# A change to a kernel

A Trainium2 kernel in raw Bass. Each change is traced through the code before it is run; then its result is given, and at the end why.

## The inputs

From the reference program:

~~~python
D_MODEL = 2048
BATCH = 1
SEQ = 256
DEPTH = 1
N_MIXERS = 2
N_META = 16
CONV_WIDTH = 31
HEAD_DIM = 64
N_HEADS = D_MODEL // HEAD_DIM
N_KV_HEADS = N_HEADS // 8
GROUP = N_HEADS // N_KV_HEADS
WINDOW = 128
BLOCK = 128
N_BUCKETS = 32
MAX_DISTANCE = 128
D_FF = ((8 * D_MODEL + 3 * 256 - 1) // (3 * 256)) * 256
QKV_WIDTH = (N_HEADS + 2 * N_KV_HEADS) * HEAD_DIM
RMS_EPS = 1e-6
LN_EPS = 1e-5
NEG_INF = -1e30
CHUNK = 64
FOX_HEADS = 8
FOX_HEAD_DIM = 128
FOX_WIDTH = FOX_HEADS * FOX_HEAD_DIM
Q_BLOCK = 128
FORGET_BIAS_INIT = 3.0
POOL_WINDOWS = (2, 4, 8, 16)
POOL_GROUPS = len(POOL_WINDOWS)
POOL_WIDTH = 1024
POOL_GROUP_DIM = POOL_WIDTH // POOL_GROUPS
N_BRANCHES = 2
IN_SPLITS = (
    FOX_WIDTH,
    2 * FOX_WIDTH,
    3 * FOX_WIDTH,
    3 * FOX_WIDTH + FOX_HEADS,
    3 * FOX_WIDTH + FOX_HEADS + POOL_WIDTH,
)
IN_COLS = 3 * FOX_WIDTH + FOX_HEADS + POOL_WIDTH + N_BRANCHES * D_MODEL
PEER_HEADS = 8
PEER_KEYS = 128
PEER_EXPERTS = PEER_KEYS * PEER_KEYS
def setup_inputs(seed=0):
    out = dict(first_inputs(seed))
    for name, value in second_inputs(seed + 1).items():
        if name != "x":
            out[name + "_2"] = value
    return out
def setup_inputs(seed=0):
    import zlib
    import numpy as np
    out = dict(_drawn_inputs(seed))
    spreads = {}
    factors = {'norm_ffn_post': 3.568,
     'norm1_g_2': 5.072,
     'q_norm_g_2': 8.0,
     'k_norm_g_2': 22.011,
     'pool_scale_2': 17.574,
     'norm2_g_2': 30.344}
    for name, (base, spread) in spreads.items():
        noise = np.random.default_rng([zlib.crc32(name.encode()), seed]).standard_normal(out[name].shape)
        drawn = base * np.exp(spread * noise) if base else spread * noise
        out[name] = jnp.asarray(drawn.astype(out[name].dtype))
    for name, factor in factors.items():
        out[name] = (out[name] * factor).astype(out[name].dtype)
    return out
~~~

## The kernel

This version passes the check below. Parts that the changes do not touch are left out, as marked.

~~~python
from contextlib import ExitStack, contextmanager
import numpy as np
import concourse.bass as bass
from concourse import mybir
D = 2048
T, META = 256, 16
TT = T // 128
KT = D // 128
L = META + T
FF = 5632
TAPS = 31
HEADS, HD = 8, 128
# ... lines 13 to 15 left out
PH, TOPK, NKEYS = 8, 16, 128
SLOTS = PH * TOPK
DENSE = 32
RMS_EPS, LN_EPS = 1e-6, 1e-5
# ... lines 20 to 33 left out
def per_round(**signals):
    full, empty = signals.pop("full", {}), signals.pop("empty", {})
    out = dict(signals)
    out.update({f"full{b}": k for b, k in full.items()})
    out.update({f"empty{b}": k for b, k in empty.items()})
    if "used" in out:
        out["split"] = out["hi"] = out["used"]
        out["quad"] = out["used"] // 4
    return out
def each(banks, k=1):
    return {b: k for b in banks}
PER_ROUND = {
    "norm0": dict(per_round(ssq=1, ms=1, root=1, rstd=1, xs=2, xs_late=1, full=each(BANKS8),
                            empty={**each(BANKS8), 0: 2}), used=1),
    "w_in": dict(per_round(used=8, conv=4, empty=each(BANKS8)), split=0, hi=0),
    "unsplit": per_round(split=-1, hi=-1),
    "ln": per_round(root=1, ln=7, silu=7, silu_hi=4, act=4, full=each((0, 1)), empty=each((0, 1))),
    "w_out": per_round(used=4, full={0: 1}, empty=each((0, 1))),
    "post": per_round(ssq=2, ms=2, root=2, rstd=1, xs=4, xs_late=4, res=8, evac=8, full=each(BANKS8), empty=each(BANKS8)),
# ... lines 53 to 59 stand in the diff
    "softmax": per_round(negmax=1, exp=1, prob=2),
    "pin": per_round(used=4, full=each((0, 1, 2)), empty=each(range(4))),
    "pool": per_round(mixed=4, evac=8, full=each(range(4, 8), 2), empty=each(range(4, 8), 2)),
    "heads": per_round(evac=2, full=each(range(4)), empty=each(range(4))),
    "merge": per_round(used=12, part=4, full=each((0, 1, 2, 4, 5, 6), 2), empty=each(BANKS8, 2)),
    "gates_0": per_round(used=4, full=each((0, 1, 2)), empty=each(range(4))),
    "gates_1": per_round(used=4, full=each((4, 5, 6)), empty=each(range(4, 8))),
    "branches": per_round(used=4, part=4, full=each((0, 1, 2, 4, 5, 6)), empty=each(BANKS8)),
# ... lines 68 to 100 left out
class Counts:
    def __init__(self):
        self.base, self.low = {}, {}
    def after(self, key, k):
        base = self.base.get(key, 0)
        assert isinstance(base, int) or self.low.get(key, 0) + k > 0, (key, k)
        return base + k
    @contextmanager
    def rounds(self, engine, stage, times=1, **own):
        per = {**PER_ROUND[stage], **own}
        start, low = dict(self.base), dict(self.low)
        if times == 1:
            yield 0
            start, low = self.base, self.low
        else:
            with engine.Fori(0, times) as i:
                self.base = {**start, **{key: start.get(key, 0) + i * k for key, k in per.items()}}
                yield i
        self.base = {**start, **{key: start.get(key, 0) + times * k for key, k in per.items()}}
        self.low = {**low, **{key: low.get(key, 0) + times * k for key, k in per.items()}}
    def past(self, stage, times=1):
        for key, k in PER_ROUND[stage].items():
            self.base[key] = self.base.get(key, 0) + times * k
            self.low[key] = self.low.get(key, 0) + times * k
def wait(engine, semaphore, value):
    if not (isinstance(value, int) and value <= 0):
        engine.wait_ge(semaphore, value)
def two_layers(nc, stream, dense_u, columns, x, meta, b_out, g_mix_post, g_ffn_post, g_norm2, w_forget,
# ... lines 129 to 131 left out
    K = 1024
    at = (nc.sbuf_base + 63) // 64 * 64
    names = set()
    def place(name, shape, offset, dt=f32):
        assert name not in names
        names.add(name)
        return nc.alloc_sbuf_tensor_at(name, shape, dt, offset=offset)
# ... lines 139 to 148 left out
    ones = keep("s_ones", [128, 128])
# ... lines 150 to 160 left out
    fg = keep("s_forget", [128, 6, TT * HEADS])
# ... lines 162 to 171 left out
    a_hi = keep("s_a_hi", [128, KT, L], f32r)
    a_lo = keep("s_a_lo", [128, KT, L], f32r)
    S = at
# ... lines 175 to 196 left out
    h_hi = place("s_h_hi", [128, 4, T], S + 38 * K, f32r)
    h_lo = place("s_h_lo", [128, 4, T], S + 42 * K, f32r)
    qk = place("s_qk", [128, 2 * HEADS, T], S + 0)
# ... lines 200 to 207 stand in the diff
    at_hi = place("s_at_hi", [128, HEADS, T], S + 61 * K, f32r)
    at_lo = place("s_at_lo", [128, HEADS, T], S + 69 * K, f32r)
    bias_t = place("s_bias_t", [128, 2, 384], S + 61 * K)
# ... lines 211 to 215 left out
    merged = place("s_merged", [128, KT, T], S + 0)
# ... lines 217 to 223 left out
    ROUTES, GROUPS = TT * PH, TOPK // BATCH
# ... lines 225 to 273 left out
    with ExitStack() as ctx:
        bank = [ctx.enter_context(nc.psum_tensor(f"bank{b}", [128, 512], f32)) for b in range(8)]
        def sem(name):
            return ctx.enter_context(nc.semaphore(name))
# ... lines 278 to 280 left out
        xs_late_ready = sem("xs_late_ready")
        panel_used = sem("panel_used")
        bank_full = [sem(f"bank_full{b}") for b in range(8)]
        bank_empty = [sem(f"bank_empty{b}") for b in range(8)]
# ... lines 285 to 294 left out
        root_ready = sem("root_ready")
# ... lines 296 to 301 left out
        silu_ready, silu_hi = sem("silu_ready"), sem("silu_hi")
        act_ready = sem("act_ready")
        hhi_ready, hlo_ready = sem("hhi_ready"), sem("hlo_ready")
# ... lines 305 to 311 stand in the diff
        merged_hi, xn_ready = sem("merged_hi"), sem("xn_ready")
        iota_ready = sem("iota_ready")
        xnt_ready, res_taken = sem("xnt_ready"), sem("res_taken")
# ... lines 315 to 357 left out
        def _(pool):
            n = Counts()
            pool.memset(ident[:, :], 0.0).then_inc(pool_step, 1)
            pool.memset(ones[:, :], 1.0).then_inc(pool_step, 1)
            pool.memset(tri_ones[:, :], 1.0).then_inc(pool_step, 1)
            pool.memset(causal[:, :], 0.0).then_inc(pool_step, 1)
            pool.iota(inv_count_i[:, :], pattern=[[1, 16]], base=1, channel_multiplier=0).then_inc(pool_step, 1)
            pool.memset(a_lo[:, :, T:L].bitcast(f32), 0.0).then_inc(pool_step, 1)
            n.base["pool_step"] = 6
            pool.wait_ge(pool_step, n.base["pool_step"])
            pool.affine_select(out=ident[:, :], in_=ident[:, :], compare_op=ALU.not_equal, fill=1.0,
                               base=0, pattern=[[-1, 128]], channel_multiplier=1).then_inc(const_ready, 1)
            pool.affine_select(out=tri_ones[:, :], in_=tri_ones[:, :], compare_op=ALU.is_ge, fill=0.0,
                               base=0, pattern=[[1, 256]], channel_multiplier=-1).then_inc(const_ready, 1)
            pool.affine_select(out=causal[:, :], in_=causal[:, :], compare_op=ALU.is_ge, fill=MASKED,
                               base=0, pattern=[[-1, 128]], channel_multiplier=1).then_inc(const_ready, 1)
# ... lines 374 to 378 left out
            def step(ins):
                ins.then_inc(pool_step, 1)
                n.base["pool_step"] += 1
# ... lines 382 to 388 stand in the diff
            link(pool.memset(pin[:, :, 0:PADP], 0.0))
            for g, w in enumerate(POOL_WINDOWS):
                src, s = pin[:, 2 * g:2 * g + 2, :], 1
# ... lines 392 to 403 left out
                pool.tensor_tensor(some, some, own[:, :, PADP:], ALU.subtract).then_inc(mixed_ready, 1)
            pool.wait_ge(act_ready, 4 + 4)
            pool.dma_start(g2_row[:, :], g_norm2.partition_broadcast(128)).then_inc(late_loaded, 16)
            pool.dma_start(keys_sb[:, :, :], keys).then_inc(late_loaded, 16)
            pool.iota(iota_i[:, :], pattern=[[1, NKEYS]], base=0, channel_multiplier=0).then_inc(iota_ready, 1)
# ... lines 409 to 412 left out
            def gather_u(k):
# ... lines 414 to 417 left out
                wait(pool, dot_ready, k + 1 - NU)
# ... lines 419 to 421 left out
            def gather_v(k):
# ... lines 423 to 430 left out
                wait(pool, v_used, (k - NV) // 4 + 1)
# ... lines 432 to 440 left out
        def _(act):
            n = Counts()
            def col(name, k):
                return cols[:, COL[name] + k:COL[name] + k + 1]
            def split_hi(c):
                s = (c + 1) % 4
                act.wait_ge(raw_loaded[s], n.after("quad", (c + 1) // 4 + 1) * 16)
                act.wait_ge(panel_used, n.after("used", c))
                act.activation(w_hi[s % 2][:, :], raw[s][:, :], ACT.Copy).then_inc(hi_ready, 1)
# ... lines 450 to 452 left out
            def root(k, width=TT):
                act.wait_ge(ms_ready, n.after("ms", k))
                act.activation(stat[:, 4:4 + width], stat[:, 4:4 + width], ACT.Sqrt).then_inc(root_ready, 1)
            def mean_root(k):
                act.wait_ge(ms_ready, n.after("ms", k))
                act.activation(stat[:, 4:4 + TT], stat[:, 0:TT], ACT.Sqrt, scale=1.0 / D, bias=stat[:, 8:9]).then_inc(root_ready, 1)
            def early_root():
                act.activation(stat[:, 10:11], stat[:, 10:11], ACT.Sqrt)
            def transposed_hi(gain):
                for b in range(4):
                    for t in range(TT):
                        act.wait_ge(bank_full[4 * t + b], n.after(f"full{4 * t + b}", 1))
                        where = slice(t * 128, (t + 1) * 128)
                        if not gain:
                            act.activation(a_hi[:, 4 * b:4 * b + 4, where], four_tiles(4 * t + b), ACT.Copy).then_inc(evac_hi, 1)
# ... lines 468 to 472 left out
            with n.rounds(act, "norm0"):
# ... lines 474 to 484 left out
                act.activation(xs0[:, 0, :], xres[:, 0, :], ACT.Copy, scale=stat[:, 4:5]).then_inc(xs_ready, 1)
                act.activation(meta_sb[:, :], meta_sb[:, :], ACT.Copy, scale=stat[0:META, 6:7]).then_inc(xs_ready, 1)
# ... lines 487 to 503 left out
            act.activation(shift[:, :], bank[2][:, 0:T], ACT.Copy, scale=1.0 / 256).then_inc(shift_ready, 1)
# ... lines 505 to 507 left out
            def conv_squared(first, last):
                act.wait_ge(conv_ready, last)
                act.activation(sq[:, first:last, :], cvo[:, first:last, :], ACT.Square).then_inc(square_ready, 1)
# ... lines 511 to 514 left out
            for s in (2, 3):
                act.wait_ge(raw_loaded[s], n.after("quad", 1) * 16)
                act.activation(w_hi[s % 2][:, :], raw[s][:, :], ACT.Copy).then_inc(hi_ready, 1)
# ... lines 518 to 520 left out
            with n.rounds(act, "ln"):
                act.wait_ge(bank_empty[1], n.after("empty1", 1))
                act.activation(rstd[:, :], rstd[:, :], ACT.Sqrt, bias=stat[:, 9:10]).then_inc(root_ready, 1)
                for m in range(7):
                    some = slice(m, m + 1) if m < 4 else slice(4 * (m - 3), 4 * (m - 2))
                    act.wait_ge(ln_ready, n.after("ln", m + 1))
# ... lines 527 to 529 left out
                    if m > 4:
                        act.wait_ge(silu_ready, n.after("silu", m + 1))
                        act.activation(a_hi[:, some, 0:T], sq[:, some, :], ACT.Copy).then_inc(silu_hi, 1)
                for g in range(2):
                    some = slice(4 * g, 4 * g + 4)
                    act.activation(a_hi[:, some, 0:T], sq[:, some, :], ACT.Copy).then_inc(silu_hi, 1)
# ... lines 536 to 549 left out
            def post(gain):
# ... lines 551 to 559 left out
                for c in range(4):
                    part = slice(c * 512, (c + 1) * 512)
                    act.activation(xs[:, 0, part], xres[:, 0, part], ACT.Copy, scale=stat[:, 4:5]).then_inc(xs_ready, 1)
# ... lines 563 to 565 left out
            def ffn(first):
                for blk in range(2):
# ... lines 568 to 581 left out
                    for j in range(2):
                        b = c0 + 2 + j
                        act.wait_ge(bank_empty[b], n.after(f"empty{b}", 1))
                        act.activation(h_hi[:, 2 * blk + j, :], hf[:, 2 * blk + j, :], ACT.Copy).then_inc(hhi_ready, 1)
# ... lines 586 to 600 left out
            def copies_out(i, dst, offset):
                for j in range(4):
                    if j < 3:
                        act.wait_ge(bank_full[j], n.after(f"full{j}", 1))
                    else:
                        act.wait_ge(panel_used, n.after("used", 4))
                    act.activation(dst[:, bass.ds(i * 4 + j, 1), offset:offset + T].rearrange("p a t -> p (a t)"),
# ... lines 608 to 622 stand in the diff
                    act.activation(fg[:, 1, :], fg[:, 0, :], ACT.Abs).then_inc(z_step, 1)
                    act.wait_ge(z_step, n.after("z_step", 1))
# ... lines 625 to 647 stand in the diff
                        split_hi(c)
                    for t in range(TT):
                        if t == 0:
# ... lines 651 to 653 left out
                        act.activation(vrow[:, t, r * 512:(r + 1) * 512], bank[4 + t][:, :], ACT.Copy).then_inc(bank_empty[4 + t], 1)
# ... lines 655 to 665 left out
            def pooled(half):
                for j in range(4 * half, 4 * half + 4):
                    b = 4 + j % 4
                    act.wait_ge(bank_full[b], n.after(f"full{b}", half + 1))
                    act.activation(po_hi[:, j, :], bank[b][:, 0:T], ACT.Copy, scale=col("pool_scale", j)).then_inc(evac_hi, 1)
            def gates_0(i):
                for j in range(4):
                    if j < 3:
                        act.wait_ge(bank_full[j], n.after(f"full{j}", 1))
                    else:
                        act.wait_ge(panel_used, n.after("used", 4))
                    act.activation(merged[:, bass.ds(i * 4 + j, 1), :].rearrange("p a t -> p (a t)"), bank[j][:, 0:T], ACT.Sigmoid)\
                        .then_inc(bank_empty[j], 1)
            def gates_1():
                wait(act, part_ready, n.after("part", 0))
# ... lines 681 to 697 left out
            with n.rounds(act, "gates_1"):
                for r in range(HEADS // 2):
                    with n.rounds(act, "heads"):
                        for e in range(2):
                            act.wait_ge(bank_full[e], n.after(f"full{e}", 1))
                            act.activation(pts[:, e, :], bank[e][:, 0:384], ACT.Copy).then_inc(bank_empty[e], 1)
                        split_hi(r)
                        for e in range(2):
                            act.wait_ge(bank_full[2 + e], n.after(f"full{2 + e}", 1))
                            act.activation(at_hi[:, 2 * r + e, :], bank[2 + e][:, 0:T], ACT.Copy).then_inc(evac_hi, 1)
                gates_1()
# ... lines 709 to 730 stand in the diff
                    ins = chunk_squared(xres, xs, t, i, 8)
                return ins
            for i in range(4):
                with n.rounds(act, "w_out_2"):
                    for c in range(4):
                        split_hi(c)
# ... lines 737 to 778 left out
            def spreads(g):
                act.wait_ge(hid_ready, g + 1)
                wait(act, v_used, g + 1 - NW)
# ... lines 782 to 793 left out
            def slots_transposed(t):
                act.wait_ge(bank_full[6 + t], slots_full[t])
                act.activation(slots_t[t][:, :], bank[6 + t][:, 0:3 * SLOTS], ACT.Copy).then_inc(bank_empty[6 + t], 1)
            slots_full = [n.after(f"full{6 + t}", 1) for t in range(TT)]
            def one_keys(f):
# ... lines 799 to 801 left out
                wait(act, one_key_used, f - 1)
# ... lines 803 to 806 left out
                four = one_key[:, f % 2 * 4 * NKEYS:(f % 2 + 1) * 4 * NKEYS]
                act.wait_ge(distance_ready, f + 1)
                act.activation(four, four, ACT.Relu, scale=-1.0, bias=1.0).then_inc(one_key_ready, 1)
# ... lines 810 to 827 left out
        def _(dve):
            n = Counts()
            def col(name, k):
                return cols[:, COL[name] + k:COL[name] + k + 1]
            def step(ins):
                ins.then_inc(dve_step, 1)
                n.base["dve_step"] = n.base.get("dve_step", 0) + 1
            def settled(back=0):
                dve.wait_ge(dve_step, n.base["dve_step"] - back)
            def link(ins):
                step(ins)
                settled()
            def split_lo(c):
                s = (c + 1) % 4
                dve.wait_ge(hi_ready, n.after("hi", c + 1))
                dve.tensor_tensor(w_lo[s % 2][:, :], raw[s][:, :], w_hi[s % 2][:, :].bitcast(f32), ALU.subtract)\
                    .then_inc(split_ready, 1)
# ... lines 845 to 855 left out
            def transposed_lo(gain, b):
                for t in range(TT):
                    dve.wait_ge(evac_hi, n.after("evac", 2 * b + t + 1))
                    where = slice(t * 128, (t + 1) * 128)
                    if not gain:
                        four = slice(4 * b, 4 * b + 4), where
# ... lines 862 to 943 left out
            with n.rounds(dve, "ln"):
# ... lines 945 to 952 left out
                dve.wait_ge(root_ready, n.after("root", 1))
# ... lines 954 to 969 left out
            for i in range(4):
                with n.rounds(dve, "w_out"):
# ... lines 972 to 974 left out
                    for t in range(TT):
# ... lines 976 to 980 left out
                        dve.tensor_tensor(yrow[:, t, part], bank[t][:, :], bout_row[:, part], ALU.add).then_inc(bank_empty[t], 1)
# ... lines 982 to 984 left out
            def post(row, gain):
# ... lines 986 to 992 left out
                dve.wait_ge(root_ready, n.after("root", 1))
# ... lines 994 to 998 left out
                for c in range(4):
                    part = slice(c * 512, (c + 1) * 512)
                    for t in range(TT):
                        dve.scalar_tensor_tensor(xres[:, t, part], gained[:, t, part], stat[:, 4 + t:5 + t], xres[:, t, part],
                                                 ALU.mult, ALU.add).then_inc(res_ready, 1)
# ... lines 1004 to 1006 left out
                for c in range(4):
                    part = slice(c * 512, (c + 1) * 512)
                    dve.tensor_scalar(xs[:, 1, part], xres[:, 1, part], stat[:, 5:6], None, ALU.mult).then_inc(xs_late_ready, 1)
# ... lines 1010 to 1017 left out
            def ffn(first, last=False):
                for blk in range(2):
# ... lines 1020 to 1023 left out
                    for j in range(2):
# ... lines 1025 to 1032 left out
                        dve.tensor_tensor(h_lo[:, f, :], hf[:, f, :], h_hi[:, f, :].bitcast(f32), ALU.subtract).then_inc(hlo_ready, 1)
                for c in range(8, 11 if last else 12):
                    split_lo(c)
                for b in range(8):
# ... lines 1037 to 1044 left out
                    else:
                        dve.tensor_tensor(dst, dst, bank[b][:, :], ALU.add).then_inc(bank_empty[b], 1)
            with n.rounds(dve, "ffn"):
                ffn(True)
            with n.rounds(dve, "ffn", FF // 512 - 2):
                ffn(False)
            with n.rounds(dve, "ffn"):
                ffn(False, True)
            for b in range(8):
                dve.wait_ge(bank_empty[b], n.after(f"empty{b}", 0))
            with n.rounds(dve, "post"):
# ... lines 1056 to 1067 stand in the diff
                        dve.wait_ge(bank_full[6 + t], n.after(f"full{6 + t}", 1))
                        dve.tensor_tensor(fg[:, 0, t * HEADS:(t + 1) * HEADS], bank[6 + t][:, 0:HEADS], fb[:, :], ALU.add)\
                            .then_inc(bank_empty[6 + t], 1)
                    dve.wait_ge(z_ln, n.after("z_ln", 1))
                    link(dve.tensor_scalar(fg[:, 3, :], fg[:, 1, :], 1.0, None, ALU.add))
                    step(dve.reciprocal(fg[:, 4, :], fg[:, 3, :]))
                    link(dve.tensor_scalar(fg[:, 5, :], fg[:, 3, :], -1.0, None, ALU.add))
                    link(dve.tensor_tensor(fg[:, 5, :], fg[:, 1, :], fg[:, 5, :], ALU.subtract))
                    link(dve.tensor_tensor(fg[:, 5, :], fg[:, 5, :], fg[:, 4, :], ALU.mult))
# ... lines 1077 to 1107 stand in the diff
                dve.tensor_copy(cq[:, :], bank[6][:, 0:TT * HEADS]).then_inc(bank_empty[6], 1)
                dve.wait_ge(bank_empty[6], n.after("empty6", 1))
            def scores(r):
                with n.rounds(dve, "score"):
                    for e in range(2):
# ... lines 1113 to 1116 left out
                        dve.tensor_scalar(bias_t[:, e, 128:384], bank[e][:, 0:256], -1.0, cq[:, HEADS + h:HEADS + h + 1],
                                          ALU.mult, ALU.add).then_inc(bank_empty[e], 1)
# ... lines 1119 to 1122 left out
                        dve.scalar_tensor_tensor(lg1[:, h, :], bank[2 + e][:, 128:384], HD ** -0.5, bias_t[:, e, 128:384],
                                                 ALU.mult, ALU.add).then_inc(bank_empty[2 + e], 1)
# ... lines 1125 to 1135 left out
            with n.rounds(dve, "v"):
# ... lines 1137 to 1141 left out
                dve.wait_ge(bank_empty[3], n.after("empty3", 0))
                link(dve.tensor_tensor(lg0[:, :, :], lg0[:, :, :], mask, ALU.add))
                step(dve.tensor_reduce(negmax[:, 0:HEADS], lg0[:, :, :], AX.X, ALU.max))
                split_lo(3)
                link(dve.tensor_tensor(lg1[:, :, 128:256], lg1[:, :, 128:256], mask, ALU.add))
                link(dve.tensor_reduce(negmax[:, HEADS:2 * HEADS], lg1[:, :, :], AX.X, ALU.max))
                dve.tensor_scalar(negmax[:, :], negmax[:, :], -1.0, None, ALU.mult).then_inc(negmax_ready, 1)
            def pooled(half):
                for j in range(4 * half, 4 * half + 4):
                    b = 4 + j % 4
# ... lines 1152 to 1162 stand in the diff
                    else:
                        dve.wait_ge(panel_used, n.after("used", 2))
                    dve.wait_ge(bank_empty[j], n.after(f"empty{j}", 0))
# ... lines 1166 to 1171 stand in the diff
                    else:
                        dve.wait_ge(panel_used, n.after("used", 4))
                    dve.wait_ge(bank_empty[4 + j], n.after(f"empty{4 + j}", 0))
                    dve.tensor_tensor(gate1[:, j, :], gate1[:, j, :], bank[4 + j][:, 0:T], ALU.mult).then_inc(bank_empty[4 + j], 1)
                for j in range(4):
                    dve.wait_ge(bank_empty[4 + j], n.after(f"empty{4 + j}", 1))
                    dve.tensor_tensor(merged_tile(j), merged_tile(j), gate1[:, j, :], ALU.add).then_inc(part_ready, 1)
                dve.wait_ge(part_ready, n.after("part", 4))
# ... lines 1180 to 1194 left out
            with n.rounds(dve, "gates_1"):
                for r in range(HEADS // 2):
                    with n.rounds(dve, "heads"):
                        split_lo(r)
                        for e in range(2):
                            dve.wait_ge(evac_hi, n.after("evac", e + 1))
                            dve.tensor_tensor(at_lo[:, 2 * r + e, :], bank[2 + e][:, 0:T], at_hi[:, 2 * r + e, :].bitcast(f32),
# ... lines 1202 to 1219 stand in the diff
                        split_lo(c)
                    for t in range(TT):
                        if t == 0:
# ... lines 1223 to 1226 left out
                        dve.tensor_tensor(dst, dst, bank[t][:, :], ALU.add).then_inc(bank_empty[t], 1)
# ... lines 1228 to 1265 left out
            def pairs_experts(th):
# ... lines 1267 to 1278 left out
                wait(dve, v_index_ready, th - 1)
# ... lines 1280 to 1297 left out
            def dot(k):
# ... lines 1299 to 1303 left out
                wait(dve, dot_ready, k)
# ... lines 1305 to 1307 left out
            def one_keys_2(m):
# ... lines 1309 to 1311 left out
                wait(dve, one_key_used, 2 * (m - 3))
# ... lines 1313 to 1389 left out
        def _(pe):
            n = Counts()
            def into(b, k):
                wait(pe, bank_empty[b], n.after(f"empty{b}", k))
# ... lines 1394 to 1416 left out
            def feature_major(banks, tokens, c0, panels, kper, k, only=None, ready=None, between=None):
                width = len(banks) * 128
                for c in only or range(panels):
                    s = panel(c0 + c)
                    for j, b in enumerate(banks):
                        for kk in range(kper):
                            kt = c * kper + kk
                            if kt == 0:
                                into(b, k)
                            if ready and j == 0 and kt % 4 == 0:
                                pe.wait_ge(bank_empty[4 + kt // 4], ready[kt // 4])
                            where = slice(kk * width + j * 128, kk * width + (j + 1) * 128)
                            right = tokens(kt)
                            ins = product(bank[b][:, 0:right[0].shape[-1]], (w_hi[s][:, where], w_lo[s][:, where]), right,
                                          kt == 0, kt == panels * kper - 1)
                        if j == len(banks) - 1:
                            ins.then_inc(panel_used, 1)
                        elif c == panels - 1:
                            ins.then_inc(bank_full[b], 1)
                        if between and c == 0 and j == 0:
                            between()
# ... lines 1438 to 1454 left out
            def tokens(k):
                return a_hi[:, k, 0:T], a_lo[:, k, 0:T]
            pe.wait_ge(const_ready, 3)
            with n.rounds(pe, "norm0"):
                for t, ready in ((0, xs_ready), (1, xs_late_ready)):
                    pe.wait_ge(ready, 1)
# ... lines 1461 to 1491 left out
            with n.rounds(pe, "ln"):
# ... lines 1493 to 1505 left out
                pe.matmul(bank[1][:, 0:T], ones[:, :], sq[:, KT - 1, :], start=False, stop=True).then_inc(bank_full[1], 1)
# ... lines 1507 to 1519 left out
            with n.rounds(pe, "w_out"):
                plain_panels()
                token_major((0, 1), only=(2, 3), ready=lambda c, kk: kk or pe.wait_ge(act_ready, c - 1))
            with n.rounds(pe, "w_out", 3):
                token_major((0, 1), ready=lambda c, kk: kk or c > 1 or pe.wait_ge(act_ready, c + 3))
            def halves(late=False):
# ... lines 1526 to 1528 left out
                def rest():
# ... lines 1530 to 1532 left out
            def ffn(between, ready):
# ... lines 1534 to 1550 left out
            with n.rounds(pe, "post"):
                rest = halves()
            ready = [n.after(f"empty{b}", 0) for b in range(4, 8)]
            with n.rounds(pe, "ffn"):
                ffn(rest, ready)
            with n.rounds(pe, "ffn", FF // 512 - 1):
                ffn(None, None)
# ... lines 1558 to 1567 stand in the diff
                    into(6 + t, 0)
                    for k in range(KT):
                        tile = slice(t * 128, (t + 1) * 128)
# ... lines 1571 to 1592 stand in the diff
                    into(6, 0)
                    first, second = fg[:, 5, 0:HEADS], fg[:, 5, HEADS:2 * HEADS]
                    pe.matmul(bank[6][:, 0:HEADS], tri_ones[:, 0:128], first, start=True, stop=True)
                    pe.matmul(bank[6][:, HEADS:2 * HEADS], ones[:, :], first, start=True, stop=False)
                    pe.matmul(bank[6][:, HEADS:2 * HEADS], tri_ones[:, 0:128], second, start=False, stop=True).then_inc(bank_full[6], 1)
                    lfb_done = n.after("lfb", 1)
                return lfb_done
            def scores(r):
                with n.rounds(pe, "score"):
                    for e in range(2):
# ... lines 1603 to 1605 left out
                        pe.matmul(bank[e][:, 128:256], lfb[:, 1, h, :], tri_ones[:, 0:128], start=False, stop=True).then_inc(bank_full[e], 1)
# ... lines 1607 to 1610 left out
            for r in range(2):
                with n.rounds(pe, "v"):
                    for c in range(4):
                        token_major((4, 5), (c,))
                        if 4 * r + c == 0:
                            lfb_done = cumulative()
# ... lines 1617 to 1623 stand in the diff
                for j in range(4 * half, 4 * half + 4):
                    b, g = 4 + j % 4, j // 2
                    pe.wait_ge(mixed_ready, n.after("mixed", g + 1))
                    into(b, half)
# ... lines 1628 to 1633 left out
            def branches():
                feature_major((0, 1, 2, 3), lambda k: (at_hi[:, k, :], at_lo[:, k, :]), 0, 2, 4, 0)
                feature_major((4, 5, 6, 7), lambda k: (po_hi[:, k, :], po_lo[:, k, :]), 2, 2, 4, 0)
# ... lines 1637 to 1672 left out
            with n.rounds(pe, "w_out_2", 4):
                token_major((0, 1), ready=lambda c, kk: kk or pe.wait_ge(act_ready, 4 + c + 1))
            with n.rounds(pe, "post_2"):
                rest = halves(late=True)
            ready = [n.after(f"empty{b}", 0) for b in range(4, 8)]
# ... lines 1678 to 1688 left out
            for r in range(4):
                with n.rounds(pe, "query"):
                    feature_major((0, 1, 2, 3), tokens, 0, 4, 4, 0, only=(0,), ready=None if r else ready,
                                  between=None if r else rest)
# ... lines 1693 to 1737 left out
            def adds(g):
                t, last = g // (PH * GROUPS), g == ROUTES * GROUPS - 1
# ... lines 1740 to 1779 left out
def laid_out(a):
# ... lines 1781 to 1788 left out
    w_in = a["conv_w_in"][0].reshape(KT, 128, 2, KT, 128).transpose(3, 2, 1, 0, 4)
    first = w_in.reshape(-1, 128, 2048)
    gate_up = np.stack([narrow(a["ffn_w_gate"][0]), narrow(a["ffn_w_up"][0])], 1)
    ffn = np.concatenate([gate_up.reshape(FF // 512, 8, 128, 2048), a["ffn_w_down"][0].reshape(FF // 512, 4, 128, 2048)], 1)
# ... lines 1793 to 1796 left out
    merge = np.concatenate([gates[0:4], gates[4:8], wide(a["w_branch_attn_2"][0]), wide(a["w_branch_pool_2"][0])], 1)
# ... lines 1798 to 1833 left out
~~~

## The check

Each version is built for the chip and then run in the instruction-level simulator with its race detector on. The run must end, and the outputs must be finite and agree with the reference within bounds. A version can fail by a data race, a semaphore race, a deadlock, NaN or inf, wrong values, a read of memory that it has not written, or a refusal by the build. The simulator fills memory that was never written with NaN and refuses most reads of bytes that still belong to an earlier tile.

## Change 1, to the kernel above

~~~diff
--- before.py
+++ after.py
@@ -53,7 +53,8 @@
     "ffn": per_round(used=12, hhi=4, hlo=4, full={**each((0, 2, 4, 6), 2), **each((1, 3, 5))}, empty=each(BANKS8, 2)),
     "qk": per_round(used=4, full=each((0, 1, 2)), empty=each(range(4))),
     "forget": per_round(z_step=2, z_ln=1, logf=1, full=each((6, 7)), empty=each((6, 7))),
-    "qknorm": per_round(qsq=1, root=1, qkn=1, full=each((6, 7)), empty=each((6, 7))),
+    "head_sums": per_round(qsq=4, root=1, rs=1, full={5: 1}, empty={5: 1}),
+    "head_scales": per_round(full=each((6, 7), 4), empty=each((6, 7), 4)),
     "v": per_round(used=4, full={4: 1}, empty=each((4, 5))),
     "cum": per_round(lfb=1, full={6: 1}, empty={6: 1}),
     "score": per_round(full=each(range(4)), empty=each(range(4))),
@@ -200,8 +201,10 @@
     vrow = place("s_vrow", [128, TT, HEADS * HD], S + 16 * K)
     pin = place("s_pin", [128, 8, PADP + T], S + 24 * K)
     mixed = place("s_mixed", [128, 8, T], S + 33 * K)
-    qsq = place("s_qsq", [128, 4, T], S + 41 * K)
-    qrs = place("s_qrs", [128, 4, T], S + 45 * K)
+    qsq = place("s_qsq", [128, 2 * HEADS, T], S + 53 * K)
+    head_rs = place("s_head_rs", [2 * HEADS, T], S + 41 * K)
+    row_of = place("s_row_of", [2 * HEADS, 2 * HEADS, 128], S + 33 * K)
+    column_of = place("s_column_of", [128, 2 * HEADS, 2 * HEADS], S + 76 * K)
     lg0 = place("s_lg0", [128, HEADS, 128], S + 41 * K)
     lg1 = place("s_lg1", [128, HEADS, 256], S + 45 * K)
     lfb = place("s_lfb", [128, TT, HEADS, 128], S + 53 * K)
@@ -305,7 +308,8 @@
         wfhi_ready, wflo_ready = sem("wfhi_ready"), sem("wflo_ready")
         counts_ready = sem("counts_ready")
         z_step, z_ln, logf_ready = sem("z_step"), sem("z_ln"), sem("logf_ready")
-        qsq_ready, qkn_ready = sem("qsq_ready"), sem("qkn_ready")
+        qsq_ready = sem("qsq_ready")
+        rs_ready, of_ready = sem("rs_ready"), sem("of_ready")
         lfb_ready = sem("lfb_ready")
         negmax_ready, exp_ready, prob_ready = sem("negmax_ready"), sem("exp_ready"), sem("prob_ready")
         mixed_ready, part_ready = sem("mixed_ready"), sem("part_ready")
@@ -382,7 +386,16 @@
             def link(ins):
                 step(ins)
                 pool.wait_ge(pool_step, n.base["pool_step"])
-            for stage, times in (("norm0", 1), ("w_in", 4), ("unsplit", 1), ("ln", 1), ("w_out", 4), ("post", 2), ("ffn", FF // 512), ("qk", 4), ("forget", 1), ("pin", 2)):
+            for stage, times in (("norm0", 1), ("w_in", 4), ("unsplit", 1), ("ln", 1), ("w_out", 4), ("post", 2), ("ffn", FF // 512)):
+                n.past(stage, times)
+            pool.wait_ge(xs_late_ready, n.after("xs_late", 0))
+            step(pool.memset(row_of[:, :, :], 0.0))
+            link(pool.memset(column_of[:, :, :], 0.0))
+            pool.affine_select(out=column_of[:, :, :], in_=column_of[:, :, :], compare_op=ALU.not_equal, fill=1.0,
+                               base=0, pattern=[[1, 2 * HEADS], [-1, 2 * HEADS]], channel_multiplier=0).then_inc(of_ready, 1)
+            pool.affine_select(out=row_of[:, :, :], in_=row_of[:, :, :], compare_op=ALU.not_equal, fill=1.0,
+                               base=0, pattern=[[-1, 2 * HEADS], [0, 128]], channel_multiplier=1).then_inc(of_ready, 1)
+            for stage, times in (("qk", 4), ("forget", 1), ("pin", 2)):
                 n.past(stage, times)
             pool.wait_ge(counts_ready, 1)
             pool.wait_ge(bank_empty[3], n.after("empty3", 0))
@@ -608,15 +621,18 @@
                                    bank[j][:, 0:T], ACT.Copy).then_inc(bank_empty[j], 1)
             act.wait_ge(small_loaded, 48)
             act.activation(wf_hi[:, :, :], wf_raw[:, :, :], ACT.Copy).then_inc(wfhi_ready, 1)
-            with n.rounds(act, "qk"):
-                for c in range(1, 4):
-                    split_hi(c)
-                copies_out(0, qk, 0)
-            with n.rounds(act, "qk", 3) as i:
-                for c in range(4):
-                    split_hi(c)
-                copies_out(i + 1, qk, 0)
-            heads_stored = n.after("empty3", 0)
+            def heads_squared(i):
+                act.wait_ge(bank_empty[3], n.after("empty3", 0))
+                act.activation(qsq[:, 4 * i:4 * i + 4, :], qk[:, 4 * i:4 * i + 4, :], ACT.Square).then_inc(qsq_ready, 1)
+            for i in range(4):
+                with n.rounds(act, "qk"):
+                    for c in range(4):
+                        if i or c:
+                            split_hi(c)
+                        if i and c == 0:
+                            heads_squared(i - 1)
+                    copies_out(i, qk, 0)
+            heads_squared(3)
             def log_sigmoid():
                 with n.rounds(act, "forget"):
                     act.wait_ge(bank_empty[7], n.after("empty7", 1))
@@ -625,23 +641,20 @@
                     act.activation(fg[:, 1, :], fg[:, 1, :], ACT.Exp, scale=-1.0).then_inc(z_step, 1)
                     act.wait_ge(z_step, n.after("z_step", 2))
                     act.activation(fg[:, 2, :], fg[:, 1, :], ACT.Ln, bias=1.0).then_inc(z_ln, 1)
-            def head_norm(g, c):
-                with n.rounds(act, "qknorm"):
-                    act.wait_ge(bank_empty[3], heads_stored)
-                    wait(act, qkn_ready, n.after("qkn", 0))
-                    act.activation(qsq[:, :, :], qk[:, 4 * g:4 * g + 4, :], ACT.Square).then_inc(qsq_ready, 1)
-                    split_hi(c)
-                    act.wait_ge(bank_empty[7], n.after("empty7", 1))
-                    act.activation(qrs[:, :, :], qrs[:, :, :], ACT.Sqrt).then_inc(root_ready, 1)
             for r in range(2):
                 with n.rounds(act, "pin"):
                     split_hi(0)
                     if r == 0:
                         log_sigmoid()
-                    head_norm(2 * r, 1)
+                    split_hi(1)
+                    if r == 0:
+                        with n.rounds(act, "head_sums"):
+                            act.wait_ge(bank_empty[5], n.after("empty5", 1))
+                            act.activation(head_rs[:, :], head_rs[:, :], ACT.Sqrt).then_inc(root_ready, 1)
                     split_hi(2)
-                    head_norm(2 * r + 1, 3)
+                    split_hi(3)
                     copies_out(r, pin, PADP)
+            n.past("head_scales")
             for r in range(2):
                 with n.rounds(act, "v"):
                     for c in range(4):
@@ -709,22 +722,32 @@
             with n.rounds(act, "branches"):
                 for c in range(4):
                     split_hi(c)
-            with n.rounds(act, "merge", 3) as i:
+            def merge(i):
                 with n.rounds(act, "gates_0"):
                     for c in range(4):
                         split_hi(c)
-                    gates_0(i + 1)
+                    gates_0(i)
                 with n.rounds(act, "gates_1"):
                     for c in range(4):
                         split_hi(c)
                     gates_1()
+            def merged_split(g):
+                act.activation(a_hi[:, 4 * g:4 * g + 4, 0:T], merged[:, 4 * g:4 * g + 4, :], ACT.Copy).then_inc(merged_hi, 1)
+            with n.rounds(act, "merge", 2) as i:
+                merge(i + 1)
                 with n.rounds(act, "branches"):
                     for c in range(4):
                         split_hi(c)
+            with n.rounds(act, "merge"):
+                merge(3)
+                with n.rounds(act, "branches"):
+                    for c in range(4):
+                        split_hi(c)
+                        if c < 3:
+                            merged_split(c)
             with n.rounds(act, "merged"):
                 act.wait_ge(part_ready, n.after("part", 0))
-                for g in range(4):
-                    act.activation(a_hi[:, 4 * g:4 * g + 4, 0:T], merged[:, 4 * g:4 * g + 4, :], ACT.Copy).then_inc(merged_hi, 1)
+                merged_split(3)
             def rows_squared_2(i):
                 for t in range(TT):
                     act.wait_ge(bank_empty[t], n.after(f"empty{t}", 0))
@@ -1056,12 +1079,11 @@
                 post(gffn_row, "g_norm1")
             dve.wait_ge(wfhi_ready, 1)
             dve.tensor_tensor(wf_lo[:, :, :], wf_raw[:, :, :], wf_hi[:, :, :].bitcast(f32), ALU.subtract).then_inc(wflo_ready, 1)
-            with n.rounds(dve, "qk"):
-                for c in range(1, 4):
-                    split_lo(c)
-            with n.rounds(dve, "qk", 3):
-                for c in range(4):
-                    split_lo(c)
+            for i in range(4):
+                with n.rounds(dve, "qk"):
+                    for c in range(4):
+                        if i or c:
+                            split_lo(c)
             def log_sigmoid():
                 with n.rounds(dve, "forget"):
                     for t in range(TT):
@@ -1077,31 +1099,39 @@
                     link(dve.tensor_tensor(fg[:, 2, :], fg[:, 2, :], fg[:, 5, :], ALU.add))
                     link(dve.tensor_scalar(fg[:, 3, :], fg[:, 0, :], 0.0, None, ALU.min))
                     dve.tensor_tensor(fg[:, 5, :], fg[:, 3, :], fg[:, 2, :], ALU.subtract).then_inc(logf_ready, 1)
-            def head_norm(g, c):
-                with n.rounds(dve, "qknorm"):
-                    wait(dve, qkn_ready, n.after("qkn", 0))
-                    for p in range(2):
-                        dve.wait_ge(bank_full[6 + p], n.after(f"full{6 + p}", 1))
-                        dve.tensor_scalar(qrs[:, 2 * p:2 * p + 2, :].rearrange("p a t -> p (a t)"), bank[6 + p][:, :],
-                                          1.0 / HD, RMS_EPS, ALU.mult, ALU.add).then_inc(bank_empty[6 + p], 1)
-                    split_lo(c)
+            def heads_scaled(pairs):
+                for p in pairs:
+                    b = 6 + p % 2
+                    dve.wait_ge(bank_full[b], n.after(f"full{b}", p // 2 + 1))
+                    two = qk[:, 2 * p:2 * p + 2, :]
+                    dve.scalar_tensor_tensor(two, two, col("g_q" if p < 4 else "g_k", 0), bank[b][:, :].rearrange("p (a t) -> p a t", a=2),
+                                             ALU.mult, ALU.mult).then_inc(bank_empty[b], 1)
+            with n.rounds(dve, "pin"):
+                split_lo(0)
+                log_sigmoid()
+                split_lo(1)
+                with n.rounds(dve, "head_sums"):
+                    dve.wait_ge(bank_full[5], n.after("full5", 1))
+                    dve.tensor_scalar(head_rs[:, :], bank[5][0:2 * HEADS, 0:T], 1.0 / HD, RMS_EPS, ALU.mult, ALU.add)\
+                        .then_inc(bank_empty[5], 1)
                     dve.wait_ge(root_ready, n.after("root", 1))
-                    link(dve.reciprocal(qrs[:, :, :], qrs[:, :, :]))
-                    four = qk[:, 4 * g:4 * g + 4, :]
-                    link(dve.tensor_tensor(four, four, qrs[:, :, :], ALU.mult))
-                    dve.tensor_scalar(four, four, col("g_q" if g < 2 else "g_k", 0), None, ALU.mult).then_inc(qkn_ready, 1)
-            for r in range(2):
-                with n.rounds(dve, "pin"):
-                    split_lo(0)
-                    if r == 0:
-                        log_sigmoid()
-                    head_norm(2 * r, 1)
-                    split_lo(2)
-                    head_norm(2 * r + 1, 3)
+                    dve.reciprocal(head_rs[:, :], head_rs[:, :]).then_inc(rs_ready, 1)
+                split_lo(2)
+                split_lo(3)
+                heads_scaled(range(0, 2))
+            with n.rounds(dve, "pin"):
+                split_lo(0)
+                heads_scaled(range(2, 4))
+                split_lo(1)
+                heads_scaled(range(4, 6))
+                split_lo(2)
+                split_lo(3)
+                heads_scaled(range(6, 8))
+            n.past("head_scales")
             def cumulative_keys():
                 for t in range(TT):
-                    for h in range(HEADS):
-                        ins = dve.tensor_scalar(lfb[:, t, h, :], ones[:, :], fg[:, 5, t * HEADS + h:t * HEADS + h + 1], None, ALU.mult)
+                    ins = dve.tensor_tensor(lfb[:, t, :, :], ones[:, :].unsqueeze(1).to_broadcast([128, HEADS, 128]),
+                                            fg[:, 5, t * HEADS:(t + 1) * HEADS].unsqueeze(2).to_broadcast([128, HEADS, 128]), ALU.mult)
                 ins.then_inc(lfb_ready, 1)
             def cumulative_queries():
                 dve.wait_ge(bank_full[6], n.after("full6", 1))
@@ -1152,11 +1182,19 @@
                     dve.wait_ge(evac_hi, n.after("evac", j + 1))
                     dve.scalar_tensor_tensor(po_lo[:, j, :], bank[b][:, 0:T], col("pool_scale", j), po_hi[:, j, :].bitcast(f32),
                                              ALU.mult, ALU.subtract).then_inc(bank_empty[b], 1)
+            def merged_lo(g):
+                dve.wait_ge(merged_hi, n.after("merged_hi", g + 1))
+                dve.tensor_tensor(a_lo[:, 4 * g:4 * g + 4, 0:T], merged[:, 4 * g:4 * g + 4, :],
+                                  a_hi[:, 4 * g:4 * g + 4, 0:T].bitcast(f32), ALU.subtract).then_inc(act_ready, 1)
             def branches(i):
+                last = isinstance(i, int) and i == 3
                 def merged_tile(j):
-                    return merged[:, bass.ds(i * 4 + j, 1), :].rearrange("p a t -> p (a t)")
+                    return merged[:, 4 * i + j, :] if isinstance(i, int) else merged[:, bass.ds(i * 4 + j, 1), :].rearrange("p a t -> p (a t)")
                 split_lo(0)
                 split_lo(1)
+                if last:
+                    merged_lo(0)
+                    merged_lo(1)
                 for j in range(4):
                     if j < 3:
                         dve.wait_ge(bank_full[j], n.after(f"full{j}", 1))
@@ -1166,6 +1204,8 @@
                     dve.tensor_tensor(merged_tile(j), merged_tile(j), bank[j][:, 0:T], ALU.mult).then_inc(bank_empty[j], 1)
                 split_lo(2)
                 split_lo(3)
+                if last:
+                    merged_lo(2)
                 for j in range(4):
                     if j < 3:
                         dve.wait_ge(bank_full[4 + j], n.after(f"full{4 + j}", 1))
@@ -1202,18 +1242,19 @@
                                               ALU.subtract).then_inc(bank_empty[2 + e], 1)
             with n.rounds(dve, "branches"):
                 branches(0)
-            with n.rounds(dve, "merge", 3) as i:
+            def merge(i):
                 for stage in ("gates_0", "gates_1"):
                     with n.rounds(dve, stage):
                         for c in range(4):
                             split_lo(c)
                 with n.rounds(dve, "branches"):
-                    branches(i + 1)
+                    branches(i)
+            with n.rounds(dve, "merge", 2) as i:
+                merge(i + 1)
+            with n.rounds(dve, "merge"):
+                merge(3)
             with n.rounds(dve, "merged"):
-                for g in range(4):
-                    dve.wait_ge(merged_hi, n.after("merged_hi", g + 1))
-                    dve.tensor_tensor(a_lo[:, 4 * g:4 * g + 4, 0:T], merged[:, 4 * g:4 * g + 4, :],
-                                      a_hi[:, 4 * g:4 * g + 4, 0:T].bitcast(f32), ALU.subtract).then_inc(act_ready, 1)
+                merged_lo(3)
             for i in range(4):
                 with n.rounds(dve, "w_out_2"):
                     for c in range(4):
@@ -1558,10 +1599,29 @@
             with n.rounds(pe, "post"):
                 rest = halves()
             ready = [n.after(f"empty{b}", 0) for b in range(4, 8)]
-            with n.rounds(pe, "qk"):
-                feature_major((0, 1, 2, 3), tokens, 0, 4, 4, 0, ready=ready, between=rest)
-            with n.rounds(pe, "qk", 3):
-                feature_major((0, 1, 2, 3), tokens, 0, 4, 4, 0)
+            def head_sums(i):
+                pe.wait_ge(qsq_ready, i + 1)
+                if i == 0:
+                    pe.wait_ge(of_ready, 2)
+                    into(5, 0)
+                for m in range(4 * i, 4 * i + 4):
+                    ins = pe.matmul(bank[5][0:2 * HEADS, 0:T], column_of[:, m, :], qsq[:, m, :], start=m == 0, stop=m == 2 * HEADS - 1)
+                return ins
+            def head_scales(pairs):
+                for p in pairs:
+                    b = 6 + p % 2
+                    into(b, p // 2)
+                    for e in range(2):
+                        ins = pe.matmul(bank[b][:, e * T:(e + 1) * T], row_of[:, 2 * p + e, :], head_rs[:, :], start=True, stop=True)
+                    ins.then_inc(bank_full[b], 1)
+            for i in range(4):
+                with n.rounds(pe, "qk"):
+                    if i == 0:
+                        feature_major((0, 1, 2, 3), tokens, 0, 4, 4, 0, ready=ready, between=rest)
+                    else:
+                        feature_major((0, 1, 2, 3), tokens, 0, 4, 4, 0, only=(0,))
+                        head_sums(i - 1)
+                        feature_major((0, 1, 2, 3), tokens, 0, 4, 4, 0, only=(1, 2, 3))
             with n.rounds(pe, "forget"):
                 pe.wait_ge(wflo_ready, 1)
                 for t in range(TT):
@@ -1571,22 +1631,24 @@
                         ins = product(bank[6 + t][:, 0:HEADS], (a_hi[:, k, tile], a_lo[:, k, tile]),
                                       (wf_hi[:, k, :], wf_lo[:, k, :]), k == 0, k == KT - 1)
                     ins.then_inc(bank_full[6 + t], 1)
-            def head_norm():
-                with n.rounds(pe, "qknorm"):
-                    pe.wait_ge(qsq_ready, n.after("qsq", 1))
-                    for p in range(2):
-                        into(6 + p, 0)
-                        pe.matmul(bank[6 + p][:, :], ones[:, :], qsq[:, 2 * p:2 * p + 2, :], start=True, stop=True)\
-                            .then_inc(bank_full[6 + p], 1)
             def first_four(*only):
                 feature_major((0, 1, 2, 3), tokens, 0, 4, 4, 0, only=only)
-            for r in range(2):
-                with n.rounds(pe, "pin"):
-                    first_four(0)
-                    head_norm()
-                    first_four(1, 2)
-                    head_norm()
-                    first_four(3)
+            with n.rounds(pe, "pin"):
+                first_four(0)
+                with n.rounds(pe, "head_sums"):
+                    head_sums(3).then_inc(bank_full[5], 1)
+                first_four(1, 2)
+                pe.wait_ge(rs_ready, 1)
+                head_scales(range(0, 2))
+                first_four(3)
+            with n.rounds(pe, "pin"):
+                head_scales(range(2, 4))
+                first_four(0)
+                head_scales(range(4, 6))
+                first_four(1)
+                head_scales(range(6, 8))
+                first_four(2, 3)
+            n.past("head_scales")
             def cumulative():
                 with n.rounds(pe, "cum"):
                     pe.wait_ge(logf_ready, 1)
@@ -1617,7 +1679,8 @@
                         elif 2 <= 4 * r + c < 6:
                             if 4 * r + c == 2:
                                 pe.wait_ge(lfb_ready, lfb_done)
-                                pe.wait_ge(qkn_ready, n.after("qkn", 0))
+                                for b in (6, 7):
+                                    into(b, 0)
                             scores(4 * r + c - 2)
             n.past("softmax")
             def pooled(half):
~~~

### Trace

1. Inventory of the hunks.
- PER_ROUND: "qknorm" removed; "head_sums" (qsq 4, root, rs, bank 5) and "head_scales" (banks 6 and 7, 4 each) added.
- Buffers: qsq moved to 53K and grown; head_rs at 41K, row_of at 33K and column_of at 76K new; qrs gone.
- Semaphores: qkn_ready removed; rs_ready and of_ready added.
- Pool: waits on xs_late_ready, then fills row_of and column_of.
- ACT: qk loop unrolled with heads_squared; head_norm replaced by one Sqrt; merge split into Fori of 2 plus a single round, with merged_split(0..2) moved inside it.
- DVE: qk loop unrolled; heads_scaled; lfb by two broadcast multiplies; merged_lo(0..2) moved into branches(3); merge split as on ACT.
- PE: head_sums into bank 5, head_scales into banks 6 and 7; the scores wait changed to `into(b, 0)`.

2. Sizes. qsq is 16*256*4 = 16 KiB, 53K to 69K. row_of is 16*128*4 = 8 KiB, 33K to 41K. head_rs is 1 KiB at 41K, column_of 1 KiB at 76K. The printed neighbours are h_hi (38K to 42K), mixed (33K to 41K), lg0 (41K), lfb (53K to 61K), bias_t (61K), at_hi (61K to 69K) and at_lo (69K to 77K). Does the Pool memset of row_of hit h_hi while PE reads it? It waits for xs_late 1 + 2*4 = 9, the last xs chunk of the second post, after DVE has drained the ffn banks. h_hi is dead by then. The placement of xs and the post buffers is left out.

3. Masks. column_of has value i - j, so column m of slice m is one and the output lands on partition m. row_of has p - i, so slice m picks partition m. Shapes: lhsT [128,16] with rhs [128,256] gives [16,256] in bank 5; lhsT [16,128] with rhs [16,256] gives [128,256]. The two `start=True` matmuls in one bank use disjoint columns. The Trainium skill's PSUM page says the second start clears bits and not data, so the first half survives. heads_scaled has one PSUM tensor input, which is legal.

4. head_sums order. ACT in qk round 1 does split_hi(0), then heads_squared(0), whose bank_empty[3] wait is met by its own copies. PE does panel 0, waits qsq_ready 1, then `into(5, 0)`, which covers the transposes of post. Round 3 waits 3, and the pin call waits 4, supplied by `heads_squared(3)` before pin. No cycle.

5. head_scales order. Pair p uses bank 6 + p % 2 with `into(b, p // 2)` and full p // 2 + 1. For bank 6, pairs 0, 2, 4, 6 give 0 to 3 earlier drains. In the second pin, PE issues pairs 2 and 3, panel 0, pairs 4 and 5, panel 1, pairs 6 and 7, panels 2 and 3. DVE does split_lo(0), pairs 2 and 3, split_lo(1), pairs 4 and 5, split_lo(2), split_lo(3), pairs 6 and 7. split_hi(3) needs panel 2 used, which needs nothing of pairs 6 and 7 on DVE. It runs through. Pool writes mixed only after the last bank_empty[3], which ACT gives after the final panel_used, behind pair 7's matmuls.

6. Removed qkn wait. `into(6, 0)` and `into(7, 0)` before scores count head_scales and cum. Bank 6 then needs the cq copy, which scores on DVE needs anyway; its exact call site is left out. Bank 7 needs pair 7. qk is covered.

7. merged_split early. Could it overwrite a_hi while PE reads it for the gates? In the last branches stage, split_hi(0) waits panel_used at the base after gates_1, so PE has finished those reads. gates_1 had also waited for part 12, so groups 0 to 2 of merged are final. merged_lo(0) and merged_lo(1) follow splits that PE can release without DVE's bank drains. The order inside the round holds.

8. Counts through the new single merge. `rounds` treats the cases differently. With times above 1, `start` is the snapshot taken on entry, so what inner stages add is thrown away and only the stage's row times the trips counts. With times == 1, after the yield `start, low = self.base, self.low`, so the inner additions stay and the stage's own row is added on top. Does any inner key repeat in the outer row? For "pin" with "head_sums" and "forget" they are disjoint. For "merge", the row is used=12, part=4, fulls 2 and empties 2, which is exactly the sum of gates_0, gates_1 and branches. The old code used it only through Fori.

9. part on ACT by hand. After branches(0): 4. After `n.rounds(act, "merge", 2)`: 4 + 2*4 = 12. Inside `n.rounds(act, "merge")`, branches exits: 16. The merge exit adds its own part=4: 20. Then "merged" runs `act.wait_ge(part_ready, n.after("part", 0))`, a wait for 20.

10. Real increments. The printed source of part_ready is branches on DVE, four per call, with calls 0, 1, 2, 3: 16 in all. The wait inside branches(3) is n.after("part", 4) = 12 + 4 = 16, so DVE passes it. Then DVE enters `merged_lo(3)`, waiting merged_hi 4. ACT's fourth increment is `merged_split(3)`, placed after the wait for 20. ACT stays at 16 < 20, DVE stays at merged_hi 3, act_ready stays at 7, and PE in w_out_2 waits for 8. Pool's wait for act_ready 8 stops too.

11. Could anything else raise part_ready? No printed line after that point does, and further work depends on act_ready 8. Other keys are inflated as well: used is 12 too high on ACT and DVE, so later split_hi waits would also overshoot.

12. Weighing. The head-norm part traces clean on the printed lines, with unseen buffer placement as the remaining risk. The doubled count of the single "merge" round is certain on every schedule: ACT should stop at the part_ready wait in "merged", and the kernel should hang.

Verdict before the run: it deadlocks (chance of passing: 3 in 100).

### Result

The version deadlocked.

~~~text
DeadlockException: Deadlock detected!
simulate(): machine quiescent with 18 timeline(s) still parked — deadlock:
  core 0 I-16305: parked on SemWait { wait: SyncWait { sync_type: semaphore, id: 105, ant_name: Some("split_ready"), wait_mode: sem_ge_reg, wait_value: None, wait_reg: Some("PE_tmp_16302") }, receive_overhead_ns: 12 }
  core 0 I-19940: parked on SemWait { wait: SyncWait { sync_type: semaphore, id: 107, ant_name: Some("panel_used"), wait_mode: sem_ge_reg, wait_value: None, wait_reg: Some("SP_tmp_260") }, receive_overhead_ns: 0 }
  core 0 I-4149: parked on SemWait { wait: SyncWait { sync_type: semaphore, id: 167, ant_name: Some("part_ready"), wait_mode: sem_ge_imm, wait_value: Some(20), wait_reg: None }, receive_overhead_ns: 8 }
  core 0 I-505: parked on SemWait { wait: SyncWait { sync_type: semaphore, id: 150, ant_name: Some("act_ready"), wait_mode: sem_ge_imm, wait_value: Some(8), wait_reg: None }, receive_overhead_ns: 8 }
  core 0 I-9079: parked on SemWait { wait: SyncWait { sync_type: semaphore, id: 168, ant_name: Some("merged_hi"), wait_mode: sem_ge_imm, wait_value: Some(4), wait_reg: None }, receive_overhead_ns: 7 }
[cut]
~~~

## Trying a fix

Steps 8 to 10 found this fault. The message's `part_ready` wait for 20 is the one of step 9, against 16 increments; `merged_hi` 4 and `act_ready` 8 are step 10's stops. The DVE copy of the single "merge" round carries the same doubled row.

~~~diff
--- before.py
+++ after.py
@@ -739,11 +739,10 @@
                     for c in range(4):
                         split_hi(c)
-            with n.rounds(act, "merge"):
-                merge(3)
-                with n.rounds(act, "branches"):
-                    for c in range(4):
-                        split_hi(c)
-                        if c < 3:
-                            merged_split(c)
+            merge(3)
+            with n.rounds(act, "branches"):
+                for c in range(4):
+                    split_hi(c)
+                    if c < 3:
+                        merged_split(c)
             with n.rounds(act, "merged"):
                 act.wait_ge(part_ready, n.after("part", 0))
@@ -1252,6 +1251,5 @@
             with n.rounds(dve, "merge", 2) as i:
                 merge(i + 1)
-            with n.rounds(dve, "merge"):
-                merge(3)
+            merge(3)
             with n.rounds(dve, "merged"):
                 merged_lo(3)
~~~

Without the outer single round, gates_0, gates_1 and branches add used 12, part 4 and two per bank once, exactly the "merge" row. ACT then waits for part 16, which DVE reaches before merged_lo(3), and later split waits count truly on both engines. No instruction order or buffer changes. The remaining risk is a fault after the stop, or an overlap of row_of, column_of or qsq with a left-out buffer that the deadlock hid. Chance of passing: 85 in 100.

The patched version passed the check.

The pass confirms that the merge stages need no outer count, and that no later fault showed in the simulator; the patched version was not run on a chip. The patch cures the fault, adds no wait and gives up no overlap. Neither hunk was tested alone. A repair inside `rounds` is possible, but "pin" relies on its keeping the additions of "forget" and "head_sums".

## Why change 1 failed

`rounds` with one trip runs `start, low = self.base, self.low` after the yield, so it keeps the nested additions. An outer row may then hold only what its nested stages do not count. The rule comes from the code of `rounds`. Before the change ACT and DVE used the "merge" row, a sum of its stages, only with three trips, where `rounds` adds the row to the snapshot taken on entry. PE's use of the row is on left-out lines that no hunk touches. A chip would be harmed: no instruction ever supplies the missing increments (not run).

The trace in hindsight. The verdict before the run was right, and for the right cause; steps 8 to 10 decided it. One detail in step 10 is false: "PE in w_out_2 waits for 8". The message has PE parked on `split_ready`. ACT is stopped before the `split_hi` calls of "w_out_2", so PE likely halts at its second panel, before it reaches the wait for 8. The pass of the patched version, with the head-norm changes still in place, settles for the simulator the buffer placement left open in step 2 and the query-copy call site left open in step 6.

To carry over. When a counted loop becomes a single unrolled round around nested stages, check whether the counting helper discards or keeps the inner additions, and add up the first wait after it against the real increments.
